# A change to a kernel

A Trainium2 kernel in raw Bass for eight cores. Each change is traced through the code before it is run; then its result is given, and at the end why.

## The inputs

From the reference program:

~~~python
D_MODEL = 1024
BATCH = 8
SEQ = 4096
DEPTH = 1
N_RET_HEADS = 4
RET_QK_DIM = 128
RET_V_DIM = 2 * RET_QK_DIM
RET_QK_W = N_RET_HEADS * RET_QK_DIM
RET_V_W = N_RET_HEADS * RET_V_DIM
CHUNK = 128
ROPE_BASE = 10000.0
POOL_WINDOWS = (2, 4, 8, 16)
POOL_GROUPS = len(POOL_WINDOWS)
POOL_GROUP_DIM = 128
POOL_W = POOL_GROUPS * POOL_GROUP_DIM
D_FF = 4 * D_MODEL
IN_COLS = 2 * RET_QK_W + 2 * RET_V_W + POOL_W + 2 * D_MODEL
EPS = 1e-6
def setup_inputs(seed: int = 0) -> dict:
    key = jax.random.key(seed)
    ks = jax.random.split(key, 16)
    L = DEPTH
    f32 = jnp.float32
    def nrm(k, shape, fan_in):
        return jax.random.normal(k, shape, f32) * (fan_in ** -0.5)
    def gain(k, shape):
        return 1.0 + 0.02 * jax.random.normal(k, shape, f32)
    return {
        "x": jax.random.normal(ks[0], (BATCH, SEQ, D_MODEL), f32),
        "ln_mix": gain(ks[1], (L, D_MODEL)),
        "w_in": nrm(ks[2], (L, D_MODEL, IN_COLS), D_MODEL),
        "b_gate": 0.02 * jax.random.normal(ks[3], (L, 2 * D_MODEL), f32),
        "gn_gain": gain(ks[4], (L, RET_V_W)),
        "w_ret_up": nrm(ks[5], (L, RET_V_W, D_MODEL), RET_V_W),
        "pool_w": nrm(ks[6], (L, POOL_GROUPS, POOL_GROUP_DIM, POOL_GROUP_DIM), POOL_GROUP_DIM),
        "pool_scale": gain(ks[7], (L, POOL_W)),
        "w_pool_up": nrm(ks[8], (L, POOL_W, D_MODEL), POOL_W),
        "w_o": nrm(ks[9], (L, D_MODEL, D_MODEL), D_MODEL),
        "ln_mlp": gain(ks[10], (L, D_MODEL)),
        "w_up": nrm(ks[11], (L, D_MODEL, D_FF), D_MODEL),
        "w_down": nrm(ks[12], (L, D_FF, D_MODEL), D_FF),
        "ln_final": gain(ks[13], (D_MODEL,)),
    }
~~~

## The kernel

This version passes the check below. Parts that the changes do not touch are left out, as marked.

~~~python
import numpy as np
import ml_dtypes
from contextlib import ExitStack
import concourse.bass as bass
import concourse.mybir as mybir
from concourse.bass_utils import run_bass_kernel_spmd
F32 = mybir.dt.float32
BF16 = mybir.dt.bfloat16
I32 = mybir.dt.int32
AF = mybir.ActivationFunctionType
ALU = mybir.AluOpType
D = 1024
SEQ = 4096
NB = 8
H = 4
DK = 128
DV = 256
TT = 1024
HT = TT // 2
NTB = TT // 128
NT = SEQ // TT
NCH = 32
NRING = 5
EPS = 1e-6
GAM = [1.0 - 2.0 ** (-5.0 - h) for h in range(H)]
C_G, C_Q, C_V0, C_K, C_V1, C_GA0, C_PU, C_GA1, C_RET0, C_POOL, C_RET1, C_WO = 0, 2, 3, 4, 5, 6, 7, 8, 11, 12, 13, 14
C_UP = (16, 18, 22, 26)
C_DN = (20, 24, 28, 30)
FFN = (("up", 0), ("up", 1), ("dn", 0), ("up", 2), ("dn", 1), ("up", 3), ("dn", 2), ("dn", 3))
def gate_groups(s):
    runs = ((0, 0), (1, 0), (0, 4), (1, 4)) if s == 0 else ((0, 0), (0, 4), (1, 0), (1, 4))
    return [(i, t0 + t) for i, t0 in runs for t in range(4)]
FIRST_T = {(0, 1): (2, 3), (1, 1): (4,), (1, 2): (5,), (1, 3): (6,), (0, 4): (7,)}
def retention_steps():
    names = []
    for i in range(NTB + 2):
        if i < NTB:
            names.append(("dk", i))
        if 1 <= i <= NTB:
            names.append(("kv1", i - 1))
        if i < NTB:
            names.append(("sc", i))
        if 1 <= i <= NTB:
            names.append(("o", i - 1))
        if 2 <= i:
            names.append(("gt", i - 2))
        if i < NTB:
            names.append(("kv0", i))
    return names
STEPS = retention_steps()
K_STEPS = 7
IDLE = 40
CASTS = ("DADADADA", "PPPPAAPP", "PPPPPAAA", "PPPPPAAA")
def casts_until(c, engine):
    return sum(e == engine for row in CASTS[:c + 1] for e in row)
GATE_ORDER = (("ga", 0, 0), ("ga", 0, 1), ("pu", 0, 0), ("ga", 1, 0), ("ga", 1, 1), ("pu", 0, 1),
              ("ga", 2, 0), ("ga", 2, 1), ("ga", 3, 0), ("ga", 3, 1))
def psum_groups():
    names = []
    main, small = [0], [0]
    def big(*name):
        names.append((name, main[0] % 4))
        main[0] += 1
    def little(*name):
        names.append((name, 4 + small[0] % 2))
        small[0] += 1
    def step(s, kind, i):
        if kind == "o":
            names.append((("o", s, i, 0), 6))
            names.append((("o", s, i, 1), 7))
        elif kind in ("kv0", "kv1"):
            names.append((("kv", s, i, int(kind[2])), 4 + int(kind[2])))
        else:
            names.append(((kind, s, i), 4 if kind == "sc" else 5))
    def n1(s, tb):
        little("n1", s, tb)
    for s in range(NT):
        for i, tb in gate_groups(s):
            if s == 0 and i == 0:
                n1(0, tb)
# ... lines 81 to 85 left out
        for tb in range(NTB):
            big("k", s, tb)
            big("v", s, 1, tb)
            if tb >= 1:
                step(s, *STEPS[n])
                n += 1
        for kind, i, half in GATE_ORDER:
            for cb in range(4):
                big(kind, s, i, half, cb)
                step(s, *STEPS[n])
                n += 1
                if s == 0 and kind == "ga" and i == 3:
                    big("fold", cb, half)
        for half in range(2):
# ... lines 100 to 111 left out
        for kind, u in FFN:
            if kind == "up":
                for half in range(2):
                    for n in range(8):
                        big("up", s, u, half, n)
                        if u == 0 and half == 0 and n in (0, 2):
                            little("n2", s, 6 + n // 2)
            else:
                for tb in range(NTB):
                    big("dn", s, u, tb, 0)
# ... lines 122 to 126 left out
    for name, b in names:
        used[b] += 1
        table[name] = (b, used[b])
    return table
def build_program():
    nc = bass.Bass("TRN2", target_bir_lowering=False, dynamic_dma_scratch_size=4096)
    x_d = nc.dram_tensor("x", [SEQ, D], F32, kind="ExternalInput").ap()
    xt_d = nc.dram_tensor("xt", [NT * NTB, 128, D], F32, kind="ExternalInput").ap()
    wall_d = nc.dram_tensor("wall", [NCH, 128, 4096], F32, kind="ExternalInput").ap()
    ang_d = nc.dram_tensor("ang", [NT, 128, 2 * NTB * 64], F32, kind="ExternalInput").ap()
    qtab_d = nc.dram_tensor("qtab", [NT, 128, 2 * TT], F32, kind="ExternalInput").ap()
    cf_d = nc.dram_tensor("cf", [128, 240], F32, kind="ExternalInput").ap()
    rows_d = nc.dram_tensor("rows", [128, 2048], F32, kind="ExternalInput").ap()
    id_d = nc.dram_tensor("id", [128, 72], F32, kind="ExternalInput").ap()
    cb_d = nc.dram_tensor("cb", [128, 512], BF16, kind="ExternalInput").ap()
    pw_d = nc.dram_tensor("pw", [128, 512], F32, kind="ExternalInput").ap()
    wpf_d = nc.dram_tensor("wpf", [128, 4096], BF16, kind="Internal").ap()
    out_d = nc.dram_tensor("out", [SEQ, D], F32, kind="ExternalOutput").ap()
    with ExitStack() as es:
        def sb(name, shape, dt):
            return es.enter_context(nc.sbuf_tensor(name, shape, dt))
        def sem(name):
            return es.enter_context(nc.semaphore(name))
# ... lines 150 to 171 left out
        ps = [es.enter_context(nc.psum_tensor("ps%d" % i, [128, 512], F32)) for i in range(8)]
# ... lines 173 to 185 left out
        s_init = sem("s_init")
        s_pwb = sem("s_pwb")
        st_fold = sem("st_fold")
        s_sq1, s_sq2, s_sqf = sem("s_sq1"), sem("s_sq2"), sem("s_sqf")
# ... lines 190 to 239 left out
        G = psum_groups()
        def bank(*name):
            return ps[G[name][0]]
        def full(*name):
            return ps_full[G[name][0]], G[name][1]
        def free(*name):
            return ps_free[G[name][0]], G[name][1]
        def folded(g, i):
            return ring[C_POOL % NRING][:, g * 1024 + i * 512:g * 1024 + (i + 1) * 512]
        def cast_block(c, kc):
            cols = slice(kc * 512, (kc + 1) * 512)
            return ring[c][:, cols], w32[c][:, cols], l_w[c][kc // 2]
        def x_block(s, tb):
            return x_d[s * TT + tb * 128:s * TT + (tb + 1) * 128, :]
        def x_src(s, tb):
            return xr[tb] if s == 0 else xrow[tb % 2]
        def x_loaded(s, tb):
            return (l_x0[tb], 16) if s == 0 else (l_xrow[tb % 2], 16 * (4 * (s - 1) + tb // 2 + 1))
        def x_T_loaded(s, tb):
            return l_xin[tb % 4], 16 * (2 * (s - 1) + tb // 4 + 1)
        def last_group(p):
            s, c = divmod(p, NCH)
            if c < 2:
                return ("g", s, c, 7)
            if c < 11:
                return (("q", s, 7), ("v", s, 0, 7), ("k", s, 7), ("v", s, 1, 7), ("ga", s, 0, 1, 3), ("pu", s, 0, 1, 3),
                        ("ga", s, 1, 1, 3), ("ga", s, 2, 1, 3), ("ga", s, 3, 1, 3))[c - 2]
            if c < 16:
                return (("ret", s, 1, 3), ("pool", s, 1, 7), ("ret", s, 1, 7), ("wo", s, 7, 0), ("wo", s, 7, 1))[c - 11]
            kind, u = FFN[(c - 16) // 2]
            return (kind, s, u, 1, 3 + 4 * (c % 2)) if kind == "up" else (kind, s, u, 7, c % 2)
        def sync_program(sp):
            def load_angles(s):
                if s > 0:
                    sp.wait_ge(*free("k", s - 1, 7))
                sp.dma_start(out=cst[:].rearrange("p t b f -> p (t b f)"), in_=ang_d[s]).then_inc(l_ang, 16)
            def load_qtab(s):
                if s > 0:
                    sp.wait_ge(s_sq1, NTB * (s + 1))
                sp.dma_start(out=qtab.rearrange("p t c -> p (t c)"), in_=qtab_d[s]).then_inc(l_qtab, 16)
            def load_residual(s, half):
                sp.wait_ge(*free("pool", s, half, 7))
                for tb in range(4 * half, 4 * half + 4):
                    sp.dma_start(out=xr[tb], in_=x_block(s, tb)).then_inc(l_res[tb], 16)
            def load_next_xT(s, tb):
                if tb >= 4:
                    sp.wait_ge(*free("n1", s, tb - 4))
                else:
                    sp.wait_ge(*full("kv", s - 1, 7, 1))
                sp.dma_start(out=xin[tb % 4], in_=xt_d[s * NTB + tb].rearrange("p (k t) -> p k t", k=8)).then_inc(l_xin[tb % 4], 16)
            def load_next_x(s, tb):
                if tb >= 2:
                    sp.wait_ge(s_sq1, NTB * s + tb - 1)
                else:
                    sp.wait_ge(*full("pool", s - 1, 1, 7))
                sp.dma_start(out=xrow[tb % 2], in_=x_block(s, tb)).then_inc(l_xrow[tb % 2], 16)
            def load_row(i):
                sp.dma_start(out=rows[i][:], in_=rows_d[:, i * 1024:(i + 1) * 1024]).then_inc(l_rows[i], 16)
            def store_last():
                r0 = SEQ - 128
                for i in range(2):
                    sp.wait_ge(s_fin, NT * NTB + i)
                    sp.dma_start(out=out_d[r0:SEQ, i * 512:(i + 1) * 512], in_=xr[NTB - 1][:, i * 512:(i + 1) * 512]).then_inc(st_out, 16)
            def store_out(s, tb):
                sp.wait_ge(s_fin, NTB * s + tb + 1)
                sp.dma_start(out=out_d[s * TT + tb * 128:s * TT + (tb + 1) * 128, :], in_=xr[tb]).then_inc(st_out, 16)
            def load_w32(c, *pieces):
                for j in pieces:
                    cols = slice(j * 1024, (j + 1) * 1024)
                    sp.dma_start(out=w32[c][:, cols], in_=wall_d[c][:, cols]).then_inc(l_w[c][j], 16)
# ... lines 310 to 328 left out
            for s in range(NT):
# ... lines 330 to 333 left out
                if s == 0:
                    sp.wait_ge(*free("fold", 3, 0))
                    sp.wait_ge(*free("fold", 3, 1))
                    sp.dma_start(out=wpf_d, in_=ring[C_POOL % NRING][:]).then_inc(st_fold, 16)
                load_residual(s, 0)
                load_residual(s, 1)
# ... lines 340 to 346 left out
                for tb in range(NTB):
                    if s == NT - 1 and tb == NTB - 1:
                        store_last()
                    else:
                        store_out(s, tb)
            sp.wait_ge(st_out, 16 * (NT * NTB + 1))
        def tensor_program(pe):
            def claim(*name):
                b, n = G[name]
                if n > 1:
                    pe.wait_ge(ps_free[b], n - 1)
                return ps[b]
            def weights(s, c):
                p = s * NCH + c
                if p < 4:
                    pe.wait_ge(s_wA, casts_until(c, "A"))
                    if c == 0:
                        pe.wait_ge(s_wD, casts_until(c, "D"))
                    else:
                        pe.wait_ge(s_wP, casts_until(c, "P"))
                else:
                    pe.wait_ge(l_ring[p % NRING], 16 * (p // NRING + (p % NRING == 4)))
                return ring[p % NRING][:, :].rearrange("p (k c) -> p k c", k=4 if c == C_POOL else 8)
            def gemm(out, pairs, done):
                for i, (lhsT, rhs) in enumerate(pairs):
                    ins = pe.matmul(out, lhsT=lhsT, rhs=rhs, start=i == 0, stop=i == len(pairs) - 1)
                ins.then_inc(done, 1)
            def transposes(pb, src, done):
                pv = pb[:].bitcast(BF16).rearrange("p (k c) -> p k c", k=8)
                for kc in range(8):
                    ins = pe.transpose(out=pv[:, kc, :], in_=src[:, kc * 128:(kc + 1) * 128], identity=ident)
                ins.then_inc(done, 1)
            def norm1T(tb):
                pb = claim("n1", 0, tb)
                pe.wait_ge(s_xn1, tb + 1)
                transposes(pb, xn[tb % 2], full("n1", 0, tb)[0])
            def idle_products():
                for _ in range(IDLE):
                    pe.matmul(ps[6][:, 0:128], lhsT=ident, rhs=ident, start=True, stop=True)
            def norm1_spread(s, tb):
                pb = claim("n1", s, tb)
                pe.wait_ge(s_xn1, NTB * s + tb + 1)
                gemm(pb[:, 0:128], [(parts[tb % 2][:, i * 128:(i + 1) * 128], ident) for i in range(2)], full("n1", s, tb)[0])
            def norm2T(s, tb):
                pb = claim("n2", s, tb)
                pe.wait_ge(s_xn2, NTB * s + tb + 1)
                transposes(pb, xn[tb % 2], full("n2", s, tb)[0])
            def rows(w, tb, *name):
                pb = claim(*name)
                gemm(pb[:], [(hT[:, kc, tb * 128:(tb + 1) * 128], w[:, kc, :]) for kc in range(8)], full(*name)[0])
            def cols(w, cb, src, half, *name):
                pb = claim(*name)
                gemm(pb[:], [(w[:, kc, cb * 128:(cb + 1) * 128], src[:, kc, half * HT:(half + 1) * HT]) for kc in range(8)], full(*name)[0])
            def step(s, kind, i):
                if kind == "dk":
# ... lines 402 to 406 left out
                    ins.then_inc(full("dk", s, i)[0], 1)
                elif kind == "sc":
                    pb = claim("sc", s, i)
                    pe.wait_ge(s_rot, 2 * NTB * s + 4 * (i // 4 + 1))
# ... lines 411 to 413 left out
                    ins.then_inc(full("sc", s, i)[0], 1)
                elif kind == "o":
                    for hp in range(2):
                        po = claim("o", s, i, hp)
# ... lines 418 to 426 left out
                        ins.then_inc(full("o", s, i, hp)[0], 1)
                elif kind == "gt":
                    pb = claim("gt", s, i)
                    pe.wait_ge(*free("o", s, i, 1))
                    transposes(pb, sg[:, i, :], full("gt", s, i)[0])
                else:
                    hp = int(kind[2])
                    pk = claim("kv", s, i, hp)
# ... lines 435 to 441 left out
            for s in range(NT):
                if s == 0:
                    norm1T(0)
                    idle_products()
                    norm1T(1)
                wg = {}
                for i, tb in gate_groups(s):
                    if i not in wg:
                        wg[i] = weights(s, C_G + i)
                    if i == 0:
                        pe.wait_ge(*free("n1", s, tb))
                    rows(wg[i], tb, "g", s, i, tb)
                    if s == 0:
                        for b in FIRST_T.get((i, tb), ()):
                            norm1T(b)
                wq, wv0 = weights(s, C_Q), weights(s, C_V0)
                if s == 0:
                    pe.wait_ge(l_cb, 16)
                    pe.wait_ge(s_init, 4)
                for tb in range(NTB):
                    cols(wq, tb % 4, hT, tb // 4, "q", s, tb)
                    rows(wv0, tb, "v", s, 0, tb)
                wk, wv1 = weights(s, C_K), weights(s, C_V1)
                n = 0
                for tb in range(NTB):
                    rows(wk, tb, "k", s, tb)
                    rows(wv1, tb, "v", s, 1, tb)
                    if tb >= 1:
                        step(s, *STEPS[n])
                        n += 1
                wpu = None
                for kind, i, half in GATE_ORDER:
                    if kind == "pu":
                        wpu = wpu or weights(s, C_PU)
                        w = wpu
                    elif half == 0:
                        wg = weights(s, C_GA0 if i == 0 else C_GA1 + i - 1)
                        w = wg
                    for cb in range(4):
                        cols(w, cb, hT, half, kind, s, i, half, cb)
                        step(s, *STEPS[n])
                        n += 1
                        if s == 0 and kind == "ga" and i == 3:
                            wpool = weights(0, C_POOL)
                            pb = claim("fold", cb, half)
                            pe.wait_ge(s_pwb, 1)
                            gemm(pb[:], [(pwb[:, cb, :], wpool[:, cb, half * 512:(half + 1) * 512])], full("fold", cb, half)[0])
                wret = [weights(s, C_RET0)]
                wpool = weights(s, C_POOL)
                for half in range(2):
                    for tb in range(4 * half, 4 * half + 4):
                        pe.wait_ge(*free("gt", s, tb))
                    for cb in range(8):
                        if half == 0 and cb == 4:
                            wret.append(weights(s, C_RET1))
                        pb = claim("ret", s, half, cb)
                        gemm(pb[:].rearrange("p (b t) -> p b t", b=4),
                             [(wret[cb // 4][:, kc, (cb % 4) * 128:(cb % 4 + 1) * 128], gatedT[:, 4 * half:4 * half + 4, kc, :])
                              for kc in range(8)], full("ret", s, half, cb)[0])
                        pb = claim("pool", s, half, cb)
                        if cb == 0:
# ... lines 503 to 508 left out
                        if half == 0 and cb == 4:
                            step(s, *STEPS[n])
                wo = [weights(s, C_WO), weights(s, C_WO + 1)]
                for tb in range(NTB):
                    if tb % 4 == 0:
# ... lines 514 to 519 left out
                for kind, u in FFN:
                    if kind == "up":
                        w = [weights(s, C_UP[u]), weights(s, C_UP[u] + 1)]
                        for half in range(2):
                            if u == 0:
                                for tb in range(4 * half, 4 * half + 4):
                                    pe.wait_ge(*free("n2", s, tb))
                            for n in range(8):
                                cols(w[n // 4], n % 4, h2T, half, "up", s, u, half, n)
                                if u == 0 and half == 0 and n in (0, 2):
                                    norm2T(s, 6 + n // 2)
                    else:
                        w = [weights(s, C_DN[u]), weights(s, C_DN[u] + 1)]
                        for tb in range(NTB):
                            if tb % 4 == 0:
# ... lines 535 to 542 left out
        def scalar_program(act):
            def rms_of(k, n, tb, src, s_sq, s_rms):
                act.activation(out=xn[tb % 2][:], in_=src, func=AF.Square, accum_out=ssq[k][:, tb:tb + 1]).then_inc(s_sq, 1)
                act.wait_ge(s_sq, n)
                act.activation(out=rms[k][:, tb:tb + 1], in_=ssq[k][:, tb:tb + 1], func=AF.Sqrt, scale=1.0 / D, bias=epsc).then_inc(s_rms, 1)
            def norm1_a(s, tb):
                act.wait_ge(*x_loaded(s, tb))
                if s == 0 and tb >= 2:
                    act.wait_ge(*full("n1", s, tb - 2))
                act.activation(out=xn[tb % 2][:], in_=x_src(s, tb), func=AF.Square, accum_out=ssq[0][:, tb:tb + 1]).then_inc(s_sq1, 1)
            def norm2_a(s, tb):
                act.wait_ge(*free("wo", s, tb, 1))
                if tb >= 2:
                    act.wait_ge(*full("n2", s, tb - 2))
                rms_of(1, NTB * s + tb + 1, tb, xr[tb], s_sq2, s_rms2)
            def last_final_a():
                s, tb = NT - 1, NTB - 1
                act.wait_ge(*free("dn", s, 3, tb, 0))
                act.activation(out=xn[tb % 2][:, 0:512], in_=xr[tb][:, 0:512], func=AF.Square, accum_out=ssqh).then_inc(s_sqh, 1)
                act.wait_ge(s_sqh, 1)
                act.activation(out=msqh, in_=ssqh, func=AF.Identity, scale=1.0 / D, bias=epsc).then_inc(s_sqh, 1)
                act.wait_ge(*free("dn", s, 3, tb, 1))
                act.activation(out=xn[tb % 2][:, 512:1024], in_=xr[tb][:, 512:1024], func=AF.Square,
                               accum_out=ssq[2][:, tb:tb + 1]).then_inc(s_sqf, 1)
                act.wait_ge(s_sqh, 2)
                act.wait_ge(s_sqf, NT * NTB)
                act.activation(out=rms[2][:, tb:tb + 1], in_=ssq[2][:, tb:tb + 1], func=AF.Sqrt, scale=1.0 / D, bias=msqh).then_inc(s_rmsf, 1)
            def final_a(s, tb):
                act.wait_ge(*free("dn", s, 3, tb, 1))
                rms_of(2, NTB * s + tb + 1, tb, xr[tb], s_sqf, s_rmsf)
            def evict(dst, src, *name, gain=1.0):
                act.wait_ge(*full(*name))
                act.activation(out=dst, in_=src, func=AF.Copy, scale=gain).then_inc(free(*name)[0], 1)
            def evictT(dst, *name):
                evict(dst, bank(*name)[:].bitcast(BF16).rearrange("p (k c) -> p k c", k=8), *name)
            def heads(*name):
                return bank(*name)[:].rearrange("p (h c) -> p h c", h=H)
            def values(s, i, tb):
                pb = bank("v", s, i, tb)
                act.wait_ge(*full("v", s, i, tb))
                act.activation(out=vv[:, tb, i * 512:(i + 1) * 512], in_=pb[:], func=AF.Copy)
                for hl in range(2):
                    h = 2 * i + hl
                    ins = act.activation(out=vz[:, tb, h * 256:(h + 1) * 256], in_=pb[:, hl * 256:(hl + 1) * 256], func=AF.Copy,
                                         scale=vzs[:, h:h + 1])
                ins.then_inc(free("v", s, i, tb)[0], 1)
            def state_copy(s, i):
                act.wait_ge(*free("kv", s, i, 1))
                act.activation(out=Sbf[(i + 1) % 2][:], in_=St[:], func=AF.Copy).then_inc(s_sbf, 1)
            def group_norm(s, i):
                act.wait_ge(s_nmr, NTB * s + i + 1)
                for h in range(H):
                    o_ = bank("o", s, i, h // 2)[:, (h % 2) * 256:(h % 2 + 1) * 256]
                    ins = act.activation(out=o_, in_=o_, func=AF.Identity, scale=rstd[:, h:h + 1], bias=nmr[:, h:h + 1])
                ins.then_inc(s_idn, 1)
            def step(s, kind, i):
                if kind == "dk":
                    evict(kT[i % 2][:], heads("dk", s, i), "dk", s, i)
                    if i >= 2:
                        group_norm(s, i - 2)
                elif kind == "kv0" and i == NTB - 1:
                    group_norm(s, NTB - 2)
                elif kind == "kv1":
                    state_copy(s, i)
                elif kind == "gt":
                    if i == NTB - 2:
                        group_norm(s, NTB - 1)
            def cast(c):
                for kc in range(8):
                    if CASTS[c][kc] == "A":
                        dst, src, loaded = cast_block(c, kc)
                        act.wait_ge(loaded, 16)
                        act.activation(out=dst, in_=src, func=AF.Copy).then_inc(s_wA, 1)
            act.wait_ge(s_init, 1)
            act.activation(out=msqh, in_=epsc, func=AF.Square)
            for s in range(NT):
# ... lines 619 to 648 left out
                if s > 0:
                    act.wait_ge(st_out, 16 * NTB * s)
                for kind, i, half in GATE_ORDER:
                    if kind == "pu" and 2 * s + half > 0:
                        act.wait_ge(s_carry, 2 * s + half)
                    for cb in range(4):
                        name = (kind, s, i, half, cb)
                        act.wait_ge(*full(*name))
                        if kind == "pu":
                            act.activation(out=uh[:, cb, 16:528], in_=bank(*name)[:], func=AF.Copy).then_inc(free(*name)[0], 1)
                        else:
                            blk = 4 * i + cb
                            act.activation(out=gate[half][:, blk, :], in_=bank(*name)[:], func=AF.Sigmoid,
                                           bias=bgT[:, blk:blk + 1]).then_inc(free(*name)[0], 1)
                        step(s, *STEPS[n])
                        n += 1
                        if s == 0 and kind == "ga" and i == 3 and half == 0:
                            evict(folded(cb, 0), bank("fold", cb, 0)[:], "fold", cb, 0)
                step(s, *STEPS[n])
# ... lines 668 to 671 left out
                for kind, u in FFN:
                    if kind == "up":
                        for half in range(2):
                            for n in range(8):
                                r = ((s * 4 + u) * 2 + half) * 8 + n
                                if r >= 4:
                                    act.wait_ge(s_a2P if n % 2 == 0 else s_a2D, (r - 4) // 2 + 1)
                                act.wait_ge(*full("up", s, u, half, n))
                                act.activation(out=scr[:, (n % 4) * 512:(n % 4 + 1) * 512], in_=bank("up", s, u, half, n)[:],
                                               func=AF.Relu).then_inc(free("up", s, u, half, n)[0], 1)
                                if u == 0 and half == 0 and n == 2:
                                    evictT(h2T[:, :, 7 * 128:TT], "n2", s, 7)
                    else:
                        for tb in range(NTB):
                            if s < NT - 1 and u in (1, 2):
# ... lines 687 to 693 left out
        def vector_program(dve):
            def norm1_b(tb):
                dve.wait_ge(s_inv1, tb + 1)
                dve.tensor_scalar(out=xn[tb % 2][:], in0=xr[tb], scalar1=inv[0][:, tb:tb + 1], scalar2=None,
                                  op0=ALU.mult).then_inc(s_xn1, 1)
            def norm1_evict(tb):
                dve.wait_ge(*full("n1", 0, tb))
                dve.tensor_tensor(out=hT[:, :, tb * 128:(tb + 1) * 128],
                                  in0=bank("n1", 0, tb)[:].bitcast(BF16).rearrange("p (k c) -> p k c", k=8),
                                  in1=g_mix.unsqueeze(2).broadcast_to([128, 8, 128]), op=ALU.mult).then_inc(free("n1", 0, tb)[0], 1)
            def norm1_split(s, tb):
                n = NTB * s + tb + 1
                inv_ = inv[0][:, tb:tb + 1].broadcast_to([128, 128])
                hi, lo = parts[tb % 2][:, 0:128], parts[tb % 2][:, 128:256]
                dve.wait_ge(s_inv1, n)
                dve.tensor_copy(out=hi, in_=inv_).then_inc(s_hi1, 1)
                dve.wait_ge(s_hi1, n - NTB)
                dve.tensor_tensor(out=lo, in0=inv_, in1=hi, op=ALU.subtract).then_inc(s_xn1, 1)
            def norm1_apply(s, tb):
                dve.wait_ge(*x_T_loaded(s, tb))
                dve.wait_ge(*full("n1", s, tb))
                for k in range(8):
                    ins = dve.scalar_tensor_tensor(out=hT[:, k, tb * 128:(tb + 1) * 128], in0=xin[tb % 4][:, k, :], scalar=g_mix[:, k:k + 1],
                                                   in1=bank("n1", s, tb)[:, 0:128], op0=ALU.mult, op1=ALU.mult)
                ins.then_inc(free("n1", s, tb)[0], 1)
            def norm2_b(s, tb):
                n = NTB * s + tb + 1
                dve.wait_ge(s_rms2, n)
                dve.reciprocal(out=inv[1][:, tb:tb + 1], in_=rms[1][:, tb:tb + 1]).then_inc(s_inv2, 1)
                dve.wait_ge(s_inv2, n)
                if n == 1:
                    dve.wait_ge(l_rows[0], 16)
                dve.scalar_tensor_tensor(out=xn[tb % 2][:], in0=xr[tb], scalar=inv[1][:, tb:tb + 1], in1=mlp_row[:], op0=ALU.mult,
                                         op1=ALU.mult).then_inc(s_xn2, 1)
# ... lines 728 to 742 left out
            def evictT(dst, *name):
                dve.wait_ge(*full(*name))
                dve.tensor_copy(out=dst, in_=bank(*name)[:].bitcast(BF16).rearrange("p (k c) -> p k c", k=8)).then_inc(free(*name)[0], 1)
            def add_rows(tb, i, *name):
                x_ = xr[tb][:, i * 512:(i + 1) * 512]
                dve.wait_ge(*full(*name))
                dve.tensor_tensor(out=x_, in0=bank(*name)[:], in1=x_, op=ALU.add).then_inc(free(*name)[0], 1)
# ... lines 750 to 763 left out
            def rotary_k(s, tb):
                n = 2 * NTB * s + NTB + tb
                name = ("k", s, tb)
                pb = bank(*name)
                pv = pb[:].rearrange("p (h t f) -> p h t f", h=H, t=2)
                t1 = scr[:, (tb % 2) * 1024:(tb % 2) * 1024 + 512].rearrange("p (h t f) -> p h t f", h=H, t=2)
                t2 = scr[:, (tb % 2) * 1024 + 512:(tb % 2) * 1024 + 1024].rearrange("p (h t f) -> p h t f", h=H, t=2)
                cosb = cst[:, 0, tb, :].unsqueeze(1).unsqueeze(1).broadcast_to([128, H, 2, 64])
                sinb = cst[:, 1, tb, :].unsqueeze(1).broadcast_to([128, H, 64])
                dve.wait_ge(s_rot, n - 1)
                if tb == 0:
                    dve.wait_ge(l_ang, 16 * (s + 1))
                dve.wait_ge(*full(*name))
                dve.tensor_tensor(out=t1, in0=pv, in1=cosb, op=ALU.mult)
                dve.tensor_tensor(out=t2[:, :, 0, :], in0=pv[:, :, 1, :], in1=sinb, op=ALU.mult)
                dve.tensor_tensor(out=t2[:, :, 1, :], in0=pv[:, :, 0, :], in1=sinb, op=ALU.mult).then_inc(free(*name)[0], 1)
            def cast(c, kc):
                dst, src, loaded = cast_block(c, kc)
                dve.wait_ge(loaded, 16)
                dve.tensor_copy(out=dst, in_=src).then_inc(s_wD, 1)
            def copy_folded(cb):
                dve.wait_ge(*full("fold", cb, 1))
                dve.tensor_copy(out=folded(cb, 1), in_=bank("fold", cb, 1)[:]).then_inc(free("fold", cb, 1)[0], 1)
            small = [0]
            def chain(ins):
                ins.then_inc(s_gn, 1)
                small[0] += 1
                dve.wait_ge(s_gn, small[0])
            def statistics(s, i):
                for h in range(H):
                    if h % 2 == 0:
                        dve.wait_ge(*full("o", s, i, h // 2))
                    ins = dve.bn_stats(out=bst[:, h, :], in_=bank("o", s, i, h // 2)[:, (h % 2) * 256:(h % 2 + 1) * 256])
                chain(ins)
                if NTB * s + i > 0:
                    dve.wait_ge(s_nmr, NTB * s + i)
                for h in range(H):
                    ins = dve.bn_aggr(out=mv[:, h, :], in_=bst[:, h, :])
                ins.then_inc(s_agg, 1)
            def swish(s, i):
                dve.wait_ge(s_idn, NTB * s + i + 1)
                for hp in range(2):
                    sg_ = sg[:, i, hp * 512:(hp + 1) * 512]
                    dve.tensor_tensor(out=sg_, in0=bank("o", s, i, hp)[:], in1=sg_, op=ALU.mult).then_inc(free("o", s, i, hp)[0], 1)
            def step(s, kind, i):
# ... lines 809 to 814 left out
                elif kind == "sc":
                    dve.wait_ge(*full("sc", s, i))
                    dve.tensor_tensor(out=sT[i % 2][:], in0=bank("sc", s, i)[:].rearrange("p (h c) -> p h c", h=H),
                                      in1=cmask.unsqueeze(1).broadcast_to([128, H, 128]), op=ALU.mult).then_inc(free("sc", s, i)[0], 1)
                elif kind in ("kv0", "kv1"):
                    hp = int(kind[2])
                    if hp == 0 and NTB * s + i > 0:
# ... lines 822 to 830 left out
            def mix(s, half, cb):
                n = 16 * s + 8 * half + cb
                m1 = scr[:, (cb % 2) * 1024:(cb % 2) * 1024 + 512]
                m2 = scr[:, (cb % 2) * 1024 + 512:(cb % 2) * 1024 + 1024]
                if n >= 2:
                    dve.wait_ge(s_mix, n - 1)
                dve.wait_ge(*full("ret", s, half, cb))
                dve.tensor_tensor(out=m1, in0=bank("ret", s, half, cb)[:], in1=gate[half][:, cb, :], op=ALU.mult).then_inc(free("ret", s, half, cb)[0], 1)
                dve.wait_ge(*full("pool", s, half, cb))
                dve.tensor_tensor(out=m2, in0=bank("pool", s, half, cb)[:], in1=gate[half][:, 8 + cb, :],
                                  op=ALU.mult).then_inc(free("pool", s, half, cb)[0], 1)
# ... lines 842 to 846 left out
            for s in range(NT):
# ... lines 848 to 876 left out
                if s == 0:
                    dve.wait_ge(l_pw, 16)
                    for g in range(4):
                        ins = dve.tensor_scalar(out=pwb[:, g, :], in0=pwf[:, g * 128:(g + 1) * 128], scalar1=g_pool[:, g:g + 1], scalar2=None,
                                                op0=ALU.mult)
                    ins.then_inc(s_pwb, 1)
                for kind, i, half in GATE_ORDER:
                    for cb in range(4):
                        if s == 0 and kind == "ga" and i == 3 and half == 1 and cb >= 1:
                            copy_folded(cb - 1)
                        step(s, *STEPS[n])
# ... lines 888 to 890 left out
                for half in range(2):
                    for cb in range(8):
                        if cb == 0:
                            dve.wait_ge(*free("ga", s, 3, half, 3))
                        mix(s, half, cb)
                        if half == 0 and cb == 0:
# ... lines 897 to 909 left out
                for kind, u in FFN:
                    if kind == "up":
                        for half in range(2):
                            for n in (1, 3, 5, 7):
                                rt = scr[:, (n % 4) * 512:(n % 4 + 1) * 512]
                                dve.wait_ge(*free("up", s, u, half, n))
                                dve.tensor_tensor(out=aT[u % 2][:, n, half * HT:(half + 1) * HT], in0=rt, in1=rt, op=ALU.mult).then_inc(s_a2D, 1)
                    else:
                        for tb in range(NTB):
                            if s < NT - 1 and u in (1, 2):
# ... lines 920 to 929 left out
        def gpsimd_program(pool):
            small = [0]
            def chain(ins):
                ins.then_inc(s_pl, 1)
                small[0] += 1
                pool.wait_ge(s_pl, small[0])
            def rotary_q(s, j):
                t1 = scr[:, (j % 2) * 1024:(j % 2) * 1024 + 512].rearrange("p (b c) -> p b c", b=4)
                t2 = scr[:, (j % 2) * 1024 + 512:(j % 2) * 1024 + 1024].rearrange("p (b c) -> p b c", b=4)
                pool.wait_ge(*free("q", s, j))
                pool.tensor_tensor(out=qT[:, j // 4 * 4:j // 4 * 4 + 4, j % 4, :], in0=t1, in1=t2, op=ALU.add).then_inc(s_rot, 1)
            def rotary_k(s, tb):
                t1 = scr[:, (tb % 2) * 1024:(tb % 2) * 1024 + 512].rearrange("p (h t f) -> p h t f", h=H, t=2)
                t2 = scr[:, (tb % 2) * 1024 + 512:(tb % 2) * 1024 + 1024].rearrange("p (h t f) -> p h t f", h=H, t=2)
                dv = krot[:, tb, :].rearrange("p (h t f) -> p h t f", h=H, t=2)
                pool.wait_ge(*free("k", s, tb))
                pool.tensor_tensor(out=dv[:, :, 0, :], in0=t1[:, :, 0, :], in1=t2[:, :, 0, :], op=ALU.subtract)
                pool.tensor_tensor(out=dv[:, :, 1, :], in0=t1[:, :, 1, :], in1=t2[:, :, 1, :], op=ALU.add).then_inc(s_rot, 1)
            def group_rstd(s, i):
                n = NTB * s + i
                if n > 0:
                    pool.wait_ge(s_idn, n)
                pool.wait_ge(s_agg, n + 1)
                pool.tensor_tensor(out=gv, in0=mv[:, :, 1], in1=gneps, op=ALU.add).then_inc(s_rstd, 1)
                pool.wait_ge(s_rstd, 3 * n + 1)
                pool.tensor_tensor(out=rstd, in0=gv, in1=mhalf.broadcast_to([128, H]), op=ALU.pow).then_inc(s_rstd, 1)
                pool.tensor_scalar(out=nmean, in0=mv[:, :, 0], scalar1=-1.0, scalar2=None, op0=ALU.mult).then_inc(s_rstd, 1)
                pool.wait_ge(s_rstd, 3 * n + 3)
                pool.tensor_tensor(out=nmr, in0=nmean, in1=rstd, op=ALU.mult).then_inc(s_nmr, 1)
            def norm1_rstd(s, tb):
                n = NTB * s + tb + 1
                pool.wait_ge(s_sq1, n)
                pool.tensor_scalar(out=rms[0][:, tb:tb + 1], in0=ssq[0][:, tb:tb + 1], scalar1=1.0 / D, scalar2=EPS, op0=ALU.mult,
                                   op1=ALU.add).then_inc(s_rms1, 1)
                pool.wait_ge(s_rms1, n)
                pool.tensor_tensor(out=inv[0][:, tb:tb + 1], in0=rms[0][:, tb:tb + 1], in1=mhalf, op=ALU.pow).then_inc(s_inv1, 1)
            def pooling(s, half, g):
                src = uh[:, g, :]
                dst_ = pbf[:, g, half * HT:(half + 1) * HT]
                pool.wait_ge(*free("pu", s, 0, half, g))
                for lv in range(g + 1):
                    sh = 1 << lv
                    lo = 2 * sh - 1
                    dst = ptmp[lv % 2]
                    chain(pool.tensor_tensor(out=dst[:, lo:528], in0=src[:, lo:528], in1=src[:, lo - sh:528 - sh], op=ALU.add))
                    src = dst
                other = ptmp[(g + 1) % 2]
                iw = invcnt[:, g, 15:16].broadcast_to([128, 512])
                chain(pool.tensor_tensor(out=other[:, 16:528], in0=src[:, 16:528], in1=iw, op=ALU.mult))
                ins = pool.tensor_tensor(out=dst_, in0=other[:, 16:528], in1=uh[:, g, 16:528], op=ALU.subtract)
                if s == 0 and half == 0:
                    chain(ins)
                    chain(pool.tensor_tensor(out=fx, in0=src[:, 16:32], in1=invcnt[:, g, :], op=ALU.mult))
                    ins = pool.tensor_tensor(out=pbf[:, g, 0:16], in0=fx, in1=uh[:, g, 16:32], op=ALU.subtract)
                ins.then_inc(s_pbf, 1)
                pool.wait_ge(s_pbf, 8 * s + 4 * half + g + 1)
                if g == 3:
                    pool.tensor_copy(out=uh[:, :, 0:16], in_=uh[:, :, 512:528]).then_inc(s_carry, 1)
            def mix(s, half, cb):
                m1 = scr[:, (cb % 2) * 1024:(cb % 2) * 1024 + 512]
                m2 = scr[:, (cb % 2) * 1024 + 512:(cb % 2) * 1024 + 1024]
                pool.wait_ge(*free("pool", s, half, cb))
                pool.tensor_tensor(out=mixedT[:, cb, half * HT:(half + 1) * HT], in0=m1, in1=m2, op=ALU.add).then_inc(s_mix, 1)
            def load(s, *chunks):
                for c in chunks:
                    p = s * NCH + c
                    if p >= NT * NCH:
                        continue
                    if p >= NRING:
                        pool.wait_ge(*full(*last_group(p - NRING)))
                    if p == C_POOL + NRING:
                        pool.wait_ge(st_fold, 16)
                    src = wpf_d if p > NCH and p % NCH == C_POOL else wall_d[p % NCH]
                    pool.dma_start(out=ring[p % NRING][:], in_=src).then_inc(l_ring[p % NRING], 16)
            def cast(c):
                for kc in range(8):
                    if CASTS[c][kc] == "P":
                        dst, src, loaded = cast_block(c, kc)
                        pool.wait_ge(loaded, 16)
                        pool.tensor_copy(out=dst, in_=src).then_inc(s_wP, 1)
            pool.wait_ge(s_init, 2)
            for tb in range(NTB):
                norm1_rstd(0, tb)
                if tb == 3:
                    cast(1)
            cast(2)
            cast(3)
            load(0, 4)
            pool.wait_ge(l_cf, 16)
            for s in range(NT):
                load(s, 5, 6)
                for j in range(NTB):
                    rotary_q(s, j)
                load(s, 7, 8)
                for tb in range(NTB):
                    rotary_k(s, tb)
                load(s, 9, 10)
                group_rstd(s, 0)
                group_rstd(s, 1)
                load(s, 11)
                pooling(s, 0, 0)
                group_rstd(s, 2)
                pooling(s, 0, 1)
                pooling(s, 0, 2)
                group_rstd(s, 3)
                pooling(s, 0, 3)
                load(s, 12, 13)
                group_rstd(s, 4)
                pooling(s, 1, 0)
                pooling(s, 1, 1)
                group_rstd(s, 5)
                pooling(s, 1, 2)
                load(s, 14)
                group_rstd(s, 6)
                pooling(s, 1, 3)
                group_rstd(s, 7)
                load(s, 15)
                for half in range(2):
                    for cb in range(8):
                        mix(s, half, cb)
                        if half == 1 and cb == 3:
                            load(s, 16)
                load(s, 17, 18, 19, 20)
                c = 21
                for kind, u in FFN:
                    if kind == "dn":
                        if s < NT - 1 and u in (1, 2):
                            for tb in range(4 * u - 4, 4 * u):
                                norm1_rstd(s + 1, tb)
                        load(s, c, c + 1)
                        c += 2
                        continue
                    for half in range(2):
                        for n in (0, 2, 4, 6):
                            rt = scr[:, (n % 4) * 512:(n % 4 + 1) * 512]
                            pool.wait_ge(*free("up", s, u, half, n))
                            pool.tensor_tensor(out=aT[u % 2][:, n, half * HT:(half + 1) * HT], in0=rt, in1=rt, op=ALU.mult).then_inc(s_a2P, 1)
                            if half == 1 and n == 2:
                                load(s, c)
                    load(s, c + 1)
                    c += 2
        with nc.Block() as block:
            @block.tensor
            def _(pe):
                tensor_program(pe)
            @block.scalar
            def _(act):
                scalar_program(act)
            @block.vector
            def _(dve):
                vector_program(dve)
            @block.gpsimd
            def _(pool):
                gpsimd_program(pool)
            @block.sync
            def _(sp):
                sync_program(sp)
    return nc
def _host_consts():
    pos = np.arange(SEQ, dtype=np.float32)
    inv_freq = (10000.0 ** (-np.arange(64, dtype=np.float32) * 2.0 / 128.0)).astype(np.float32)
    ang = (pos[:, None] * inv_freq[None, :]).astype(np.float32)
    cosT = np.cos(ang.astype(np.float64)).astype(np.float32)
    sinT = np.sin(ang.astype(np.float64)).astype(np.float32)
    idx = np.arange(128, dtype=np.float64)
    gam = np.array(GAM, dtype=np.float64)
    cb = np.zeros((128, 640), dtype=np.float32)
    cb[:, 0:128] = np.eye(128)
    for h in range(H):
        cb[:, 128 + h * 128:128 + (h + 1) * 128] = np.diag(gam[h] ** (-idx))
    cb = cb.astype(ml_dtypes.bfloat16)
    ang = np.ascontiguousarray(np.stack([cosT, sinT]).reshape(2, NT, NTB, 128, 64).transpose(1, 3, 0, 2, 4)).reshape(NT, 128, 2 * NTB * 64)
    qtab = np.stack([np.concatenate([cosT, cosT], 1), np.concatenate([sinT, -sinT], 1)])
    qtab = np.ascontiguousarray(qtab.reshape(2, NT, TT, 128).transpose(1, 3, 0, 2)).reshape(NT, 128, 2 * TT)
    return ang, cb, qtab
def _prep(x, ln_mix, w_in, b_gate, gn_gain, w_ret_up, pool_w, pool_scale, w_pool_up, w_o, ln_mlp,
          w_up, w_down, ln_final):
    f32 = lambda a: np.asarray(a, dtype=np.float32)
    w_in, w_ret_up, w_pool_up, w_o, w_up, w_down = map(f32, (w_in, w_ret_up, w_pool_up, w_o, w_up, w_down))
    def rows8(w):
        return np.ascontiguousarray(w.reshape(8, 128, 512).transpose(1, 0, 2)).reshape(128, 4096)
    def win(j):
        return rows8(w_in[0][:, j * 512:(j + 1) * 512])
    wall = np.empty((NCH, 128, 4096), dtype=np.float32)
    for c, j in enumerate((4, 5, 0, 2, 1, 3, 7, 6, 8, 9, 10)):
        wall[c] = win(j)
    wall[C_RET0] = rows8(w_ret_up[0][:, 0:512])
    wall[C_POOL] = np.ascontiguousarray(w_pool_up[0].reshape(4, 128, 1024).transpose(1, 0, 2)).reshape(128, 4096)
    wall[C_RET1] = rows8(w_ret_up[0][:, 512:1024])
    for i in range(2):
        wall[C_WO + i] = rows8(w_o[0][:, i * 512:(i + 1) * 512])
        for u in range(4):
            wall[C_UP[u] + i] = rows8(w_up[0][:, (2 * u + i) * 512:(2 * u + i + 1) * 512])
            wall[C_DN[u] + i] = rows8(w_down[0][u * 1024:(u + 1) * 1024, i * 512:(i + 1) * 512])
    ang, cb, qtab = _host_consts()
    idx = np.arange(128, dtype=np.float64)
    gam = np.array(GAM, dtype=np.float64)
    cf = np.zeros((128, 240), dtype=np.float32)
    cf[:, 0:128] = (idx[None, :] >= idx[:, None]).astype(np.float32)
    cf[:, 128:132] = (gam[None, :] ** (128.0 - idx[:, None])).astype(np.float32)
    cf[:, 132:148] = f32(b_gate)[0].reshape(16, 128).T
    cf[:, 156:164] = f32(gn_gain)[0].reshape(8, 128).T
    cf[:, 164:168] = f32(pool_scale)[0].reshape(4, 128).T
    cf[:, 168:172] = (EPS * DK * gam[None, :] ** (-2.0 * idx[:, None])).astype(np.float32)
    for g in range(4):
        cf[:, 176 + g * 16:176 + (g + 1) * 16] = (1.0 / np.minimum(np.arange(16) + 1.0, 2.0 ** (g + 1)))[None, :]
    gains = np.ascontiguousarray(f32(ln_mix)[0].reshape(8, 128).T)
    ident = np.ascontiguousarray(np.concatenate([np.ascontiguousarray(cb[:, 0:128]).view(np.float32), gains], axis=1))
    rows = np.ascontiguousarray(np.broadcast_to(np.concatenate([f32(ln_mlp)[0], f32(ln_final)])[None, :], (128, 2 * D)))
    pw = np.ascontiguousarray(f32(pool_w)[0].transpose(2, 0, 1)).reshape(128, 512)
    return dict(wall=wall, ang=ang, qtab=qtab, cf=cf, rows=rows, id=ident, cb=np.ascontiguousarray(cb[:, 128:640]), pw=pw)
def kernel(x, ln_mix, w_in, b_gate, gn_gain, w_ret_up, pool_w, pool_scale, w_pool_up, w_o, ln_mlp,
           w_up, w_down, ln_final):
    x = np.asarray(x, dtype=np.float32)
    shared = _prep(x, ln_mix, w_in, b_gate, gn_gain, w_ret_up, pool_w, pool_scale, w_pool_up, w_o, ln_mlp,
                   w_up, w_down, ln_final)
    nc = build_program()
    xt = np.ascontiguousarray(x.reshape(NB, NT * NTB, 128, 8, 128).transpose(0, 1, 4, 3, 2)).reshape(NB, NT * NTB, 128, D)
    in_maps = [dict(x=np.ascontiguousarray(x[b]), xt=xt[b], **shared) for b in range(NB)]
    res = run_bass_kernel_spmd(nc, in_maps, core_ids=list(range(NB)))
    return np.stack([np.asarray(r["out"], dtype=np.float32) for r in res.results], axis=0)
~~~

## The check

Each version is built for the chip and then run in the instruction-level simulator with its race detector on. The run must end, and the outputs must be finite and agree with the reference within bounds. A version can fail by a data race, a semaphore race, a deadlock, NaN or inf, wrong values, a read of memory that it has not written, or a refusal by the build. The simulator fills memory that was never written with NaN and refuses most reads of bytes that still belong to an earlier tile. The race detector takes semaphore waits and drains, with what follows from them, as order. Queue order serves between TensorE's matmuls and transposes, except in the row-tile case below; on another engine it does not order a compute instruction's write after an earlier compute instruction's read, whatever the distance. It also counts as data races, when nothing orders them, two engines on one PSUM bank and 32-partition quadrant, reads included; two matmuls from different row tiles of one tiling mode into one bank and quadrant; and two Pool instructions in which different Q7 cores both read or both write the same 16 partitions, the cores being counted from each operand's start partition. A wait on an engine's compute instruction covers its earlier compute instructions. Most reads of SBUF or PSUM bytes last written under another tensor's name are refused, padding included.

## Change 1, to the kernel above

~~~diff
--- before.py
+++ after.py
@@ -23,7 +23,7 @@
 NRING = 5
 EPS = 1e-6
 GAM = [1.0 - 2.0 ** (-5.0 - h) for h in range(H)]
-C_G, C_Q, C_V0, C_K, C_V1, C_GA0, C_PU, C_GA1, C_RET0, C_POOL, C_RET1, C_WO = 0, 2, 3, 4, 5, 6, 7, 8, 11, 12, 13, 14
+C_G, C_Q, C_V0, C_K, C_V1, C_PU, C_GA0, C_GA1, C_RET0, C_POOL, C_RET1, C_WO = 0, 2, 3, 4, 5, 6, 7, 8, 11, 12, 13, 14
 C_UP = (16, 18, 22, 26)
 C_DN = (20, 24, 28, 30)
 FFN = (("up", 0), ("up", 1), ("dn", 0), ("up", 2), ("dn", 1), ("up", 3), ("dn", 2), ("dn", 3))
@@ -53,7 +53,7 @@
 CASTS = ("DADADADA", "PPPPAAPP", "PPPPPAAA", "PPPPPAAA")
 def casts_until(c, engine):
     return sum(e == engine for row in CASTS[:c + 1] for e in row)
-GATE_ORDER = (("ga", 0, 0), ("ga", 0, 1), ("pu", 0, 0), ("ga", 1, 0), ("ga", 1, 1), ("pu", 0, 1),
+GATE_ORDER = (("pu", 0, 0), ("ga", 0, 0), ("ga", 0, 1), ("ga", 1, 0), ("pu", 0, 1), ("ga", 1, 1),
               ("ga", 2, 0), ("ga", 2, 1), ("ga", 3, 0), ("ga", 3, 1))
 def psum_groups():
     names = []
@@ -262,7 +262,7 @@
             if c < 2:
                 return ("g", s, c, 7)
             if c < 11:
-                return (("q", s, 7), ("v", s, 0, 7), ("k", s, 7), ("v", s, 1, 7), ("ga", s, 0, 1, 3), ("pu", s, 0, 1, 3),
+                return (("q", s, 7), ("v", s, 0, 7), ("k", s, 7), ("v", s, 1, 7), ("pu", s, 0, 1, 3), ("ga", s, 0, 1, 3),
                         ("ga", s, 1, 1, 3), ("ga", s, 2, 1, 3), ("ga", s, 3, 1, 3))[c - 2]
             if c < 16:
                 return (("ret", s, 1, 3), ("pool", s, 1, 7), ("ret", s, 1, 7), ("wo", s, 7, 0), ("wo", s, 7, 1))[c - 11]
@@ -474,8 +474,8 @@
                     if kind == "pu":
                         wpu = wpu or weights(s, C_PU)
                         w = wpu
-                    elif half == 0:
-                        wg = weights(s, C_GA0 if i == 0 else C_GA1 + i - 1)
+                    else:
+                        wg = weights(s, C_GA0 if i == 0 else C_GA1 + i - 1) if half == 0 else wg
                         w = wg
                     for cb in range(4):
                         cols(w, cb, hT, half, kind, s, i, half, cb)
@@ -1025,23 +1025,25 @@
                     rotary_k(s, tb)
                 load(s, 9, 10)
                 group_rstd(s, 0)
-                group_rstd(s, 1)
-                load(s, 11)
+                if s == 0:
+                    pool.wait_ge(s_pwb, 1)
                 pooling(s, 0, 0)
-                group_rstd(s, 2)
                 pooling(s, 0, 1)
                 pooling(s, 0, 2)
+                group_rstd(s, 1)
+                pooling(s, 0, 3)
+                group_rstd(s, 2)
                 group_rstd(s, 3)
-                pooling(s, 0, 3)
-                load(s, 12, 13)
-                group_rstd(s, 4)
+                load(s, 11)
                 pooling(s, 1, 0)
                 pooling(s, 1, 1)
+                group_rstd(s, 4)
+                load(s, 12, 13)
+                pooling(s, 1, 2)
                 group_rstd(s, 5)
-                pooling(s, 1, 2)
+                pooling(s, 1, 3)
                 load(s, 14)
                 group_rstd(s, 6)
-                pooling(s, 1, 3)
                 group_rstd(s, 7)
                 load(s, 15)
                 for half in range(2):
@@ -1111,7 +1113,7 @@
     def win(j):
         return rows8(w_in[0][:, j * 512:(j + 1) * 512])
     wall = np.empty((NCH, 128, 4096), dtype=np.float32)
-    for c, j in enumerate((4, 5, 0, 2, 1, 3, 7, 6, 8, 9, 10)):
+    for c, j in enumerate((4, 5, 0, 2, 1, 3, 6, 7, 8, 9, 10)):
         wall[c] = win(j)
     wall[C_RET0] = rows8(w_ret_up[0][:, 0:512])
     wall[C_POOL] = np.ascontiguousarray(w_pool_up[0].reshape(4, 128, 1024).transpose(1, 0, 2)).reshape(128, 4096)
~~~

### Trace

1. The hunks, in order.
 - Constants: `C_PU` becomes 6 and `C_GA0` becomes 7, so ring slots 1 and 2 swap content.
 - `GATE_ORDER`: now pu h0, ga0 h0, ga0 h1, ga1 h0, pu h1, ga1 h1, ga2, ga3. This touches PSUM banks 0-3 numbering, `uh`, `gate` and the step interleaving.
 - `last_group`: entries for chunks 6 and 7 swap.
 - PE weight choice: `w = wg` also for half 1.
 - Pool: `pooling`, `group_rstd` and `load` are reordered, and a wait on `s_pwb` is added at s = 0.
 - Host: `wall[6]` takes column block 6 and `wall[7]` takes block 7.

2. Host and constants. Before, chunk 6 was ga0 with j = 7, and chunk 7 was pu with j = 6. Now chunk 6 is pu with j = 6, and chunk 7 is ga0 with j = 7. The columns still match their use. `C_GA1 = 8` is unchanged, so ga1, ga2, ga3 use 8, 9, 10.

3. PE weight choice. Trip 1 (pu h0) sets `wpu` from chunk 6. Trips 2 and 3 use chunk 7; at half 1 the conditional keeps `wg`. Trip 4 loads chunk 8 into `wg`. Trip 5 is pu h1 and sets `w = wpu`. Trip 6 is ga1 h1. Would the old code have multiplied it by pu weights? The old `elif half == 0` would have left `w` on `wpu`, but the new `w = wg` restores chunk 8. At the start of each tile `wg` is a dictionary, but the first ga has half 0, so the dictionary is never used as a weight.

4. Ring lifetime. Slots: chunk 6 in 1, 7 in 2, 8 in 3, 9 in 4, 10 in 0. Load 11 goes to slot 1 and waits for `last_group(6)`, index 4 of the tuple, `("pu", s, 0, 1, 3)`: the last pu product. Load 12 (slot 2) waits for `("ga", s, 0, 1, 3)`, and load 13 (slot 3) for ga1 h1 cb 3. All are the true last readers. `full(...)` is the PE's own increment, and matmuls complete in program order as the Trainium skill's TensorE page states, so earlier readers are covered.

5. PSUM numbering. `psum_groups` and the PE walk the same `GATE_ORDER`, ACT too, with fold still after the step at ga3. Counts per bank therefore follow issue order. Each gate group claims the bank used four main groups earlier, freed by ACT (or by DVE/ACT for the k and v groups before). Partly left out: psum_groups; its gate part is printed.

6. Step positions. `STEPS` has 48 entries; seven are used in the k/v loop (n = 0..6). Gate groups then take: pu h0 7-10, ga0 11-18, ga1 h0 19-22, pu h1 23-26, ga1 h1 27-30, ga2 31-38, ga3 39-46. The key entries are o0 6, dk2 8, o1 11, dk3 14, o2 17, dk4 20, o3 23, dk5 26, o4 29, dk6 32, o5 35, dk7 38, o6 41, kv0 of 7 at 43, o7 45, gt6 46.
 ACT runs `group_norm(0..5)` at dk2..dk7, 6 at n = 43 and 7 at n = 46. Each needs `s_nmr` from the matching `group_rstd`.

7. Deadlock question, first part: can Pool block before a `group_rstd` that ACT needs? `group_rstd(0)` needs statistics of o0 and precedes all pooling, so ACT passes n = 8. `pooling(0,0..2)` wait for pu frees, which ACT issues at n = 7, 8 and 9 before the step. `group_rstd(1)` needs `s_idn` for norm 0 (n = 8) and `s_agg` for o1 (n = 11); ACT needs it at n = 14. `pooling(0,3)` needs the pu free at n = 10. So `s_carry` reaches 2s+1 with nothing later than n = 11, and ACT's `act.wait_ge(s_carry, 2 * s + half)` before n = 23 closes.

8. Deadlock, middle and end. `group_rstd(2)` needs norm 1 (n = 14) and o2 (17); ACT needs it at 20. `group_rstd(3)` needs norm 2 (20) and o3 (23); ACT needs it at 26. Is o3 behind Pool? On PE it follows the product pu h1 cb 0, whose bank is freed at n = 19, and swish of o2 after norm 2. No cycle.
 Load 11 then waits for pu h1 cb 3, issued before step 26; its bank was freed at 22. `pooling(1,0)` and `(1,1)` need ACT at 23 and 24. `group_rstd(4)` needs norm 3 (26) and o4 (29); ACT needs it at 32. Load 13 waits for the ga1 h1 cb 3 product, issued ahead of step 30. The PE reaches it after o4, which needs swish 3 and so norm 3 only.
 `pooling(1,2)` is free by then. `group_rstd(5)` needs n = 32 and o5 at 35; ACT needs it at 38. Load 14 waits for ga2 h1 cb 3 ahead of step 38. `group_rstd(6)` needs 38 and 41, for 43; `group_rstd(7)` needs 43 and 45, for 46. Load 15 waits for ga3 h1 cb 3, whose product precedes step 46. All close.

9. Do weights arrive in time? Chunks 5-10 are issued before `group_rstd(0)`; load 10 needs v1 tb 7, which no step from 6 on precedes. The fold at s = 0 needs chunk 12 at n = 39; load 12 is behind `group_rstd(4)` (n = 29), so it is issued earlier. Chunk 11 is behind n = 26 and used after n = 46.

10. `uh` races. ACT writes half 1 into `uh[:, cb, 16:528]` after `s_carry` from the copy that ends `pooling(s,0,3)`. A wait on a compute instruction covers Pool's earlier compute reads. For s > 0 pu h0 is now the first gate group: ACT waits for `s_carry >= 2s`, given by `pooling(s-1,1,3)`. The `st_out` wait still stands before the loop.

11. Pool counters. `group_rstd` still runs 0..7, so `3 * n + 1` and `3 * n + 3` hold. `pooling` still runs g 0..3 in half 0 then half 1, so `8 * s + 4 * half + g + 1` and the two carries hold. Pool overwrites `pbf` in tile s only after its own mix waits on `free("pool", ...)` of tile s-1.

12. The `s_pwb` wait. DVE reads `pwf` in the pool-scale loop, after step 6 and before step 7. Formerly Pool reached pooling after `group_rstd(1)`, which implies o1 statistics, after that loop. Now only `group_rstd(0)` precedes it, so that implied order is gone; `pool.wait_ge(s_pwb, 1)` replaces it for any shared bytes with `ptmp` or `pbf`. It needs DVE to finish o0 and `l_pw`, nothing from Pool later on. The semaphore has a single increment, so no count is ambiguous. ACT also writes `uh` earlier, before step 7; whether `uh` shares bytes with `pwf` stands in the allocation lines left out and is not guessed.

13. First reads. `pooling(0,0)` reads `uh[:, g, 0:16]` early; DVE's memset of `uh` is earlier compute of DVE, so at s = 0 Pool's wait on `s_pwb` covers it. `invcnt` comes with `l_cf`, waited on before the tile loop.

14. Weighing. No fault appears in the printed lines. Partly left out: step; the DVE side keeps its order. The riskiest access is the earlier pooling at s = 0 against DVE's read of `pwf`, closed by the new `s_pwb` wait; the second is `uh` half 1 against pooling half 0, closed by `s_carry`. A small residue is the hidden allocation of `uh`. The forecast is a pass.

Verdict before the run: it passes the check (chance of passing: 86 in 100).

### Result

The version passed the check. It also gave the right result on a Trainium2 chip.

## Why change 1 passed

A near version failed with a data race:

~~~text
RaceCondition: Single-core race (core 0)
WRITE(ring1) without proper synchronization with prior op READ(ring1) which is PE instruction #767, but this WRITE is only synchronized with PE instructions through #762. The current op is SDMA packets on SWDGE queue 0 (qPoolDynamic) engines 0,1,2,3,4,5,6,7,8,9,10,11,12,13,14,15 (#7 on engine 0).
Prior Instruction I-979 :  PE Matmult out=[dt.float32@ps0_set:[[512, 128], [1, 512]]] in=[dt.bfloat16@hT_set+512:[[8192, 128], [1, 512]], dt.bfloat16@ring1_set:[[4096, 128], [1, 128]]] start_tensor_calc=True stop_tensor_calc=False tile_size=(128, 128) tile_position=(0, 0) 
[cut]
~~~

From that version to this one:

~~~diff
--- before.py
+++ after.py
@@ -475,6 +475,6 @@
                         wpu = wpu or weights(s, C_PU)
                         w = wpu
-                    elif half == 0:
-                        wg = weights(s, C_GA0 if i == 0 else C_GA1 + i - 1)
+                    else:
+                        wg = weights(s, C_GA0 if i == 0 else C_GA1 + i - 1) if half == 0 else wg
                         w = wg
                     for cb in range(4):
~~~

The weakest place is `("ga", 1, 1)`, which in the new `GATE_ORDER` follows `("pu", 0, 1)`. The branch `else:` with `if half == 0 else wg` and `w = wg` points the product back at chunk 8, in slot 3 in the first tile. The original order needed no such line, because `("ga", 1, 0)` stood directly before `("ga", 1, 1)`.

The near version kept `elif half == 0:`, so at this trip `w` stayed `wpu`, chunk 6, which in the first tile is in ring slot 1. `load(s, 11)` refills that slot after `last_group(6)`, which is `("pu", s, 0, 1, 3)`, and so does not cover the later read. The message agrees: a PE read of `ring1` with `hT_set+512`, the second half, opening a group at instruction #767, while the SWDGE write is ordered only through #762. The write is likely `load(s, 11)` and the reader likely `ga1` half 1, column block 0; the message prints neither name.

The deciding rule, from code and message, is that a refill must wait for the slot's last reader. With the right weights, the waits for chunks 11 to 15 name the true last readers. By the code, the near version would also have computed that gate from the wrong weights; its run shows only the race.

The trace in hindsight. The slot numbers in steps 1 and 4 are those of the first tile, because the slot is `p % NRING`; the distance of five chunks holds in every tile.

Step 3 decided the case: it found that the old `elif half == 0` would have left `w` on `wpu`, and closed it with `w = wg`. Step 4 then matched each refill with its last reader, but did not add that the old branch would also have made slot 1's refill too early, which is how the near version failed.

Steps 5, 8 and 12 lean partly on left-out lines: `psum_groups`, the DVE `step` and the `uh` allocation. The pass settles the doubt in step 12 about `uh` and `pwf` for the checker, and the chip run gave the right result.

To carry over. When a loop order is permuted and a variable carries the current weights from trip to trip, follow that variable through every trip, then check that each ring refill waits for the last trip that really reads the slot.
